# A change to a kernel

A Trainium2 kernel in raw Bass. Each change is traced through the code before it is run; then its result is given, and at the end why.

## The inputs

From the reference program:

~~~python
D_MODEL = 1024
BATCH = 1
SEQ = 256
DEPTH = 1
HEAD_DIM = 128
N_HEADS_MOBA = 8
N_HEADS_GDN = 8
MOBA_WIDTH = N_HEADS_MOBA * HEAD_DIM
GDN_WIDTH = N_HEADS_GDN * HEAD_DIM
MOBA_BLOCK = 256
MOBA_TOPK = 3
MOBA_Q_CHUNK = 32
GDN_CHUNK = 64
CONV_WIDTH = 4
ROPE_THETA = 10000.0
D_FF = -(-8 * D_MODEL // (3 * 256)) * 256
PLE_DIM = 256
EPS = 1e-6
IN_SIZES = (MOBA_WIDTH, MOBA_WIDTH, MOBA_WIDTH, 3 * GDN_WIDTH, GDN_WIDTH,
            N_HEADS_GDN, N_HEADS_GDN, D_MODEL, D_MODEL)
IN_SPLITS = tuple(int(s) for s in np.cumsum(IN_SIZES)[:-1])
IN_WIDTH = int(sum(IN_SIZES))
DEPTH_2 = 2
GRID_W = 64
CTX_LEN = 256
N_MOD = 6
SSD_HEADS = 16
SSD_HEAD_DIM = 64
SSD_INNER = SSD_HEADS * SSD_HEAD_DIM
SSD_GROUPS = 4
SSD_STATE = 128
SSD_CONV = 5
SSD_CHUNK = 128
SSD_BC = SSD_GROUPS * SSD_STATE
SSD_CONV_DIM = SSD_INNER + 2 * SSD_BC
SSD_STATE_COLS = SSD_CONV_DIM + 2 * SSD_HEADS
CF_CH = 1024
CF_KERNEL = 31
AB_IN = SSD_INNER + SSD_STATE_COLS + 2 * CF_CH
HG_HEADS = 8
def setup_inputs(seed=0):
    out = dict(first_inputs(seed))
    for name, value in second_inputs(seed + 1).items():
        if name != "x":
            out[name + "_2"] = value
    return out
def setup_inputs(seed=0):
    import zlib
    import numpy as np
    out = dict(_drawn_inputs(seed))
    spreads = {}
    factors = {'ctx_2': 4.794,
     'c_ctx_2': 3.672,
     'ssd_conv_b_2': 8.0,
     'ssd_d_2': 7.697,
     'ssd_norm_g_2': 3.192,
     'cf_dw_b_2': 8.0,
     'cf_ln_g_2': 4.587,
     'cf_ln_b_2': 27.106,
     'hg_lb_2': 21.544,
     'hg_norm_g_2': 3.378}
    for name, (base, spread) in spreads.items():
        noise = np.random.default_rng([zlib.crc32(name.encode()), seed]).standard_normal(out[name].shape)
        drawn = base * np.exp(spread * noise) if base else spread * noise
        out[name] = jnp.asarray(drawn.astype(out[name].dtype))
    for name, factor in factors.items():
        out[name] = (out[name] * factor).astype(out[name].dtype)
    return out
~~~

## The kernel

This version passes the check below. Parts that the changes do not touch are left out, as marked.

~~~python
from contextlib import ExitStack, contextmanager
from dataclasses import dataclass
import numpy as np
import concourse.bass as bass
from concourse import mybir
F32 = mybir.dt.float32
I32 = mybir.dt.int32
ALU = mybir.AluOpType
ACT = mybir.ActivationFunctionType
AX = mybir.AxisListType
P = 128
D = 1024
DC = D // P
SEQ = 256
EPS = 1e-6
# ... lines 16 to 19 left out
SLOTS = 6
WIDE = 256
SLOT = 2048
S_HEADS, S_HD, S_GROUPS = 16, 64, 4
# ... lines 24 to 30 left out
AHEAD = 10
# ... lines 32 to 54 left out
        self.last = [max(n for n, item in enumerate(self.item) if item[0] == slot) for slot in range(self.loop_slot)]
# ... lines 56 to 59 left out
        S = self.static
# ... lines 61 to 70 left out
def constant_table():
# ... lines 72 to 108 left out
    c["before"] = np.tile((k[None, :] < k[:, None]).astype(f).reshape(1, 16), (P, 1))
# ... lines 110 to 138 left out
def vector_plan():
    pieces, cols, tile, row = [], {}, 0, 0
    for name, n in VECTORS:
        cols[name] = []
        done = 0
# ... lines 144 to 152 left out
PIECES, COLS, VTILES = vector_plan()
class Signal:
    def __init__(self, sem):
        self.sem, self.n = sem, 0
    def by(self, instruction):
        instruction.then_inc(self.sem, 1)
        self.n += 1
    def wait(self, engine):
        engine.wait_ge(self.sem, self.n)
    def link(self, engine, instruction):
        self.by(instruction)
        self.wait(engine)
class Past:
    def __init__(self):
        self.held, self.sems, self.stages = ExitStack(), [], 0
# ... lines 168 to 182 left out
def stage(nc, *names):
    held = ExitStack()
    sems = [held.enter_context(nc.semaphore(f"{n}_{PAST.stages % 2}")) for n in names]
    with nc.Block() as block:
        @block.gpsimd
        def _(pool):
            PAST.clear(pool)
        yield (block, *sems)
    PAST.replace(held, sems)
class Feed:
    def __init__(self, nc, hold):
        self.buf = hold(nc.sbuf_tensor("weights", [P, SLOTS, SLOT], F32))
        self.loaded = [hold(nc.semaphore(f"weights_loaded{s}")) for s in range(SLOTS)]
        self.plans = []
        self.at = 0
        self.issued = 0
        self.taken = 0
        self.left = SLOTS
    def plan(self, iterations, per, source):
        assert iterations == 1 or per % SLOTS == 0
        self.plans.append((iterations, per, source))
    def load(self, sp, src, shift=0):
        slot = self.issued % SLOTS
        k, n = src.shape[1], src.shape[2]
        dst = self.buf[:, slot, 0:k * n].rearrange("p (k n) -> p k n", k=k)
        sp.dma_start(dst, src).then_inc(self.loaded[slot], 16)
        self.issued += 1
    def arrive(self, pe, shape, rounds=0):
        slot = self.taken % SLOTS
        pe.wait_ge(self.loaded[slot], 16 * (self.taken // SLOTS + 1) + 16 * rounds)
        self.taken += 1
        k, n = shape
        return self.buf[:, slot, 0:k * n].rearrange("p (k n) -> p k n", k=k)
    def first(self, sp, units):
# ... lines 217 to 222 stand in the diff
            self.load(sp, source(0, j))
        base = self.issued - min(SLOTS, per)
        if iterations == 1:
            for j in range(SLOTS, per):
                if before:
                    before(sp, 0, j)
                sp.wait_ge(matmuls_done, done[j - SLOTS])
                self.load(sp, source(0, j))
        else:
            with sp.Fori(0, iterations - 1) as i:
                for j in range(per):
                    if before:
                        before(sp, i + 1, j)
                    back = j + per - SLOTS
                    if back < per:
                        sp.wait_ge(matmuls_done, i * per_iteration + done[back])
                    else:
                        sp.wait_ge(matmuls_done, (i + 1) * per_iteration + done[back - per])
                    self.load(sp, source(i + 1, j))
            self.issued += per * (iterations - 2)
        def used_up(back):
            sp.wait_ge(matmuls_done, (back // per) * per_iteration + done[back % per])
        self.run_ahead(sp, self.issued - base, used_up, most_ahead)
    def rest(self, sp):
        _, per, source = self.plans[self.at]
# ... lines 248 to 250 left out
    def run_part(self, sp, matmuls_done, first, last, most_ahead=SLOTS):
        _, per, source = self.plans[self.at]
# ... lines 253 to 255 left out
        if last == per:
            self.run_ahead(sp, per, lambda back: sp.wait_ge(matmuls_done, back + 1), most_ahead)
    def run_ahead(self, sp, units, used_up, most=SLOTS):
        self.at += 1
        self.left = SLOTS
        if self.at < len(self.plans):
            _, per, source = self.plans[self.at]
# ... lines 263 to 268 left out
class Kit:
    def __init__(self, nc, hold):
        self.nc = nc
        self.const = hold(nc.sbuf_tensor("const", [P, KEPT_WORDS], F32))
        self.const_first = None
        self.vec = hold(nc.sbuf_tensor("vec", [P, VTILES * P], F32))
        self.bank = [hold(nc.psum_tensor(f"bank{b}", [P, 512], F32)) for b in range(8)]
        self.feed = Feed(nc, hold)
        self.tensors = 0
        self.small = {}
        self.small_loaded = hold(nc.semaphore("small_loaded"))
        self.rest_loaded = hold(nc.semaphore("rest_loaded"))
        self.token_rows = nc.dram_tensor("token_rows", (MOST_ROWS, D), F32, kind="Internal").ap()
        self.row_back = [hold(nc.semaphore(f"row_back{b}")) for b in range(2 * (2 * SEQ // P))]
        self.rows_back = 0
        self.rows_zeroed = hold(nc.semaphore("token_rows_zeroed"))
        self.ahead_loaded = [hold(nc.semaphore(f"ahead_loaded{a}")) for a in range(AHEAD)]
        self.ahead_loads = [0] * AHEAD
        self.mods_done = hold(nc.semaphore("mods_done"))
    def sb(self, name, shape):
        self.tensors += 1
        return self.nc.sbuf_tensor(f"{name}_{self.tensors}", shape, F32)
    def wait_small(self, engine):
        engine.wait_ge(self.small_loaded, 16 * len(self.small))
    def c(self, name, rows=P):
        at, n = CONST_AT[name]
        if name in FIRST_BLOCK_ONLY:
            return self.const_first[0:rows, at - KEPT_WORDS:at - KEPT_WORDS + n]
        return self.const[0:rows, at:at + n]
    def col(self, name, k=0):
        at = COLS[name][k]
        return self.vec[:, at:at + 1]
    def cols(self, name, k, n):
        at = COLS[name][k]
        assert COLS[name][k + n - 1] == at + n - 1
        return self.vec[:, at:at + n]
def turn(kit, groups):
    nc = kit.nc
    with stage(nc, "turned", "copied_v", "copied_a") as (block, turned, copied_v, copied_a):
        @block.tensor
        def _(pe):
            for n, (sources, _) in enumerate(groups):
# ... lines 311 to 317 left out
                last.then_inc(turned, 1)
        @block.vector
        def _(dve):
            for n, (sources, dst) in list(enumerate(groups))[0::2]:
                dve.wait_ge(turned, n + 1)
                total = sum(s.shape[0] for s in sources)
# ... lines 324 to 328 left out
        def _(act):
            for n, (sources, dst) in list(enumerate(groups))[1::2]:
                act.wait_ge(turned, n + 1)
                total = sum(s.shape[0] for s in sources)
# ... lines 333 to 335 left out
                act.copy(dst, src).then_inc(copied_a, 1)
# ... lines 337 to 339 left out
class NormTail:
    SIGNALS = ("norm_scaled", "norm_by_a", "norm_by_v")
    def __init__(self, kit, x, root, parts, whole, by_vector):
        self.kit = kit
        self.x, self.root, self.parts, self.whole = x, root, parts, whole
        self.biased = parts[0][3] is not None
        self.by_vector = by_vector if self.biased else tuple(range(DC))
    def bind(self, scaled, by_a, by_v):
        self.scaled, self.by_a, self.by_v = scaled, by_a, by_v
    def alike(self, out, ap):
        return ap.rearrange("p (r w) -> p r w", w=GRID_W) if len(out.shape) == 3 else ap
    def vector(self, dve):
        for c in range(DC):
            if not self.biased:
                for (sl, out, gain, _, _) in self.parts:
                    dve.scalar_tensor_tensor(out(c), self.x[:, c, sl], gain(c), self.root[:, sl], ALU.mult, ALU.mult).then_inc(self.by_v, 1)
                continue
            if self.whole is not None:
                dve.tensor_tensor(self.whole(c), self.x[:, c, :], self.root, ALU.mult).then_inc(self.scaled, len(self.parts))
# ... lines 359 to 366 left out
    def scalar(self, act):
        for c in range(DC):
            if c in self.by_vector:
                continue
            act.wait_ge(self.scaled, len(self.parts) * (c + 1))
            for (sl, out, gain, bias, _) in self.parts:
                act.activation(out(c), out(c), ACT.Identity, bias=bias(c), scale=gain(c)).then_inc(self.by_a, 1)
# ... lines 374 to 381 left out
def rmsnorm(kit, x, parts, tiles=DC, width=D, loads=None, prepare=None, root_bank=1, tail=False, whole=None, by_vector_last=(3, 7)):
    nc = kit.nc
    T = x.shape[2]
    FOURTH = T // 4
# ... lines 386 to 388 left out
    with ExitStack() as mem:
        sq = mem.enter_context(kit.sb("squares", [P, tiles, T]))
        rstd = mem.enter_context(kit.sb("rstd", [P, FOURTH]))
# ... lines 392 to 394 left out
        with stage(nc, "squared_a", "squared_v", "summed", "mean_ready", "root_ready", "inverted", "spread", "scaled", "v") as (
                block, squared_a, squared_v, summed, mean_ready, root_ready, inverted, spread, scaled, vsem):
            total, root = kit.bank[0][:, 0:FOURTH], kit.bank[root_bank][:, 0:T]
# ... lines 398 to 475 left out
    feed = kit.feed
    done, n = [], 0
# ... lines 478 to 482 left out
    def tensor(pe, ready, evacuated):
        n = 0
        for w in widths:
            unit = feed.arrive(pe, (ktiles, w))
            for m in range(w // P):
                if n >= 4:
                    pe.wait_ge(evacuated, n - 3)
                for k in range(ktiles):
                    last = pe.matmul(kit.bank[n % 4][:, 0:T], unit[:, k, m * P:(m + 1) * P], x(k),
                                     start=k == 0, stop=k == ktiles - 1)
                last.then_inc(ready, 1)
                n += 1
    def drain(eng, ready, evacuated, step, between=None):
# ... lines 496 to 503 left out
    feed = kit.feed
    done, n = [], 0
# ... lines 506 to 508 left out
    bank = lambda n: kit.bank[banks[n % len(banks)]][:, 0:T]
    def sync(sp, ready):
        feed.run(sp, ready, done)
    def tensor(pe, ready, evacuated):
        n = 0
        for w in widths:
            unit = feed.arrive(pe, (ktiles, w))
            for m in range(w // P):
                if n >= len(banks):
                    pe.wait_ge(evacuated, n - len(banks) + 1)
                for k in range(ktiles):
                    last = pe.matmul(bank(n), unit[:, k, m * P:(m + 1) * P], x(k), start=k == 0, stop=k == ktiles - 1)
                last.then_inc(ready, 1)
                n += 1
                yield n
    return sync, tensor, bank, done[-1]
def project(kit, x, ktiles, T, widths, evacuate, engine="vector", before=None):
# ... lines 526 to 543 left out
class LateNorm:
    SIGNALS = ("late_gained", "late_squared_a", "late_squared_v", "late_summed", "late_mean", "late_root", "late_inverted", "late_spread",
               "late_copied", "late_normed")
    def __init__(self, kit, mem, x, gain, gained, normed, sum_bank, root_bank):
        self.kit, self.x, self.gain, self.gained, self.normed = kit, x, gain, gained, normed
        T = x.shape[2]
        self.fourth = T // 4
        self.squares = mem.enter_context(kit.sb("squares", [P, DC, T]))
        self.rstd = mem.enter_context(kit.sb("rstd", [P, T // 4]))
        self.root = mem.enter_context(kit.sb("root", [P, T]))
        self.total, self.spread_out = kit.bank[sum_bank][:, 0:T // 4], kit.bank[root_bank][:, 0:T]
    def bind(self, gained, squared_a, squared_v, summed, mean, rooted, inverted, spread, copied, normed):
        self.gained_ready, self.squared_a, self.squared_v, self.summed, self.mean = gained, squared_a, squared_v, summed, mean
        self.rooted, self.inverted, self.spread, self.copied, self.normed_ready = rooted, inverted, spread, copied, normed
    def scalar(self, act):
        act.activation(self.rstd[:, 0:1], self.kit.c("ones")[:, 0:1], ACT.Sqrt)
        for c in range(0, DC, 2):
            act.activation(self.squares[:, c, :], self.x[:, c, :], ACT.Square).then_inc(self.squared_a, 1)
        act.wait_ge(self.mean, 1)
        act.activation(self.rstd[:, :], self.rstd[:, :], ACT.Sqrt).then_inc(self.rooted, 1)
        act.wait_ge(self.spread, 1)
        act.copy(self.root[:, :], self.spread_out).then_inc(self.copied, 1)
# ... lines 566 to 598 left out
    feed = kit.feed
    with ExitStack() as mem:
        norm = LateNorm(kit, mem, h, gain, gained, normed, 4, 5)
# ... lines 602 to 638 left out
def project_down(kit, x, T, unit_ktiles, evacuate, zero, engine="vector", before=None):
    nc = kit.nc
    feed = kit.feed
    units = len(unit_ktiles)
# ... lines 643 to 682 left out
        sq = mem.enter_context(kit.sb("head_squares", [P, pairs, 512]))
# ... lines 684 to 733 left out
    sync, tensor, bank, tiles = projection
    assert pairs == 4 and tiles == 6
    with ExitStack() as mem:
        sq = mem.enter_context(kit.sb("head_squares", [P, pairs, 512]))
# ... lines 738 to 809 left out
def softplus(kit, x, out, n, beside=None):
# ... lines 811 to 965 left out
    sync, tensor, bank, tiles = projection
# ... lines 967 to 971 left out
        sq = mem.enter_context(kit.sb("head_squares", [P, 2, 512]))
# ... lines 973 to 1047 left out
    sync, tensor, bank, tiles = projection
# ... lines 1049 to 1188 left out
MOD_CHUNKS = ((0, 1), (2, 3), (4, 5, 6), (7, 8), (9, 10, 11))
def modulation_chunk(kit, pe, used, b, bank):
    units = [kit.feed.arrive(pe, (DC, WIDE)) for _ in range(2)]
    at = (b % 4) * P
# ... lines 1193 to 1203 left out
    sums = kit.bank[1][:, 0:16].rearrange("p (t n) -> p t n", t=2)
    totals = kit.bank[1][:, 16:24]
    cond, staged, chunks = kit.cond, kit.staged, MOD_CHUNKS[0]
# ... lines 1207 to 1290 left out
        at, attn = new("a_t", 2), new("attn_t", 2)
        flat = lambda ap: ap.rearrange("p h n -> p (h n)")
        turn(kit, [([kT(h, t) for h in range(4)], flat(ktok[:, t])) for t in range(2)]
             + [([v1(h, t) for h in range(4)], flat(vtok[:, t])) for t in range(2)])
# ... lines 1295 to 1438 left out
        vn0, nw, s1, vn1 = pm[:, 0], pm[:, 1], d[:, 0], d[:, 1]
# ... lines 1440 to 1482 left out
PLE_PAIR = 4
# ... lines 1484 to 1490 left out
    feed = kit.feed
    done, m = [], 0
# ... lines 1493 to 1495 left out
    first = 2 * PLE_PAIR
    done.insert(first, first + 3)
    FOURTH = T // 4
    with ExitStack() as mem:
        sg = mem.enter_context(kit.sb("silu_gate", [P, 2, T]))
        norm = LateNorm(kit, mem, h, gain, gained, normed, 6, 7)
        rstd = mem.enter_context(kit.sb("rstd", [P, FOURTH]))
        total, root = kit.bank[6][:, 0:FOURTH], kit.bank[4][:, 0:T]
# ... lines 1504 to 1666 left out
        name, first, count, tile, row = PIECES[0]
# ... lines 1668 to 1691 left out
    def scalar(act):
        for name, first, count, tile, row in PIECES[1:]:
            act.dma_start(rows[row:row + count, tile, :], rows_of(name, inp[name])[first:first + count]).then_inc(kit.rest_loaded, 16)
        for name, (tensor, src) in small.items():
            act.dma_start(tensor[:, :, :] if len(tensor.shape) == 3 else tensor[:, :], src).then_inc(kit.small_loaded, 16)
        act.wait_ge(kit.rest_loaded, 16 * (len(PIECES) - 1 + 3))
# ... lines 1698 to 1771 left out
    gate, up, down = kpn(inp["w_ffn_gate"][0]), kpn(inp["w_ffn_up"][0]), kpn(inp["w_ffn_down"][0])
# ... lines 1773 to 1777 left out
T2 = 2 * SEQ
CTX, LAT = slice(0, SEQ), slice(SEQ, T2)
AB_Z, AB_XBC, AB_DT, AB_V, AB_G, AB_END = 0, 1024, 3072, 3104, 4128, 5152
# ... lines 1781 to 1789 left out
    rows, at = (4 * P, 4 * P * (j % 2)) if j < 4 else (2 * P, 2 * P * (j - 4))
# ... lines 1791 to 1801 left out
    units = even_units(ab)
# ... lines 1803 to 1814 left out
    base = kit.cols("mod_b_2", layer * 48, 48).rearrange("p (q b g) -> p q b g", q=3, g=4)
    with stage(kit.nc, "turned", "v") as (block, turned, vsem):
# ... lines 1817 to 1832 left out
        for who in range(2):
            v.by(dve.scalar_tensor_tensor(out[:, :, who], mod[:, 8 * scale_at:8 * scale_at + 8, who], 1.0, g, ALU.add, ALU.mult))
    return program
class Made:
    def __init__(self):
        self.order, self.n = {}, 0
    def add(self, job):
        self.n += 1
        self.order[job] = self.n
    def after(self, job):
        return self.order[job]
# ... lines 1844 to 1846 left out
    units = [ab[:, :, base + WIDE * j:base + WIDE * (j + 1)] for j in range(4) for base in (AB_G, AB_V)]
    for i in range(EVEN_PAIRS):
        at = AB_XBC + WIDE * i if i < 8 else AB_Z + WIDE * (i - 8)
# ... lines 1850 to 1853 left out
    feed = kit.feed
# ... lines 1855 to 1862 left out
    made = Made()
# ... lines 1864 to 1875 left out
        mean, rstd = sg[:, 0, :], sg[:, 1, :]
# ... lines 1877 to 2011 left out
                    act.wait_ge(made_sem, made.after(("gate", c)))
# ... lines 2013 to 2040 left out
    units = [kit.feed.arrive(pe, (DC, WIDE)) for _ in range(2)]
# ... lines 2042 to 2047 left out
def ssd(kit, inp, hn, xbc, z, out, cond, mod):
    nc = kit.nc
    feed = kit.feed
# ... lines 2051 to 2053 left out
    with ExitStack() as mem:
        y = hn.rearrange("p c t -> p (c t)").rearrange("p (t d) -> p t d", t=NT)
        with ExitStack() as m2:
# ... lines 2057 to 2123 left out
            with ExitStack() as m3:
# ... lines 2125 to 2127 left out
                with stage(nc, "cb_ready", "cb_copied", "rows_ready", "args_ready", "exp_ready", "m_ready", "xdt_ready",
# ... lines 2129 to 2202 left out
                    def _(act):
                        def exps(q):
# ... lines 2205 to 2207 left out
                            act.copy(cb[:, q % 2, :], kit.bank[q % 2][:, 0:P]).then_inc(cb_copied, 1)
# ... lines 2209 to 2216 left out
                        for q, (t, g) in enumerate(steps):
# ... lines 2218 to 2220 left out
                            act.copy(y[:, t, g * 256:(g + 1) * 256], kit.bank[6 + q % 2][:, 0:256]).then_inc(y_copied, 1)
            with ExitStack() as m3:
# ... lines 2223 to 2226 left out
                base = kit.cols("mod_b_2", 48, 48).rearrange("p (q b g) -> p q b g", q=3, g=4)
# ... lines 2228 to 2230 left out
                copies = lambda q: 2 + q
                with stage(nc, "xe_ready", "s_ready", "off_ready", "off_read", "state_ready", "v", "y_added", "staged_copied", "turned", "columns_made") as (
                        block, xe_ready, s_ready, off_ready, off_read, state_ready, vsem, y_added, staged_copied, turned, columns_made):
# ... lines 2234 to 2239 left out
                    def _(pe):
# ... lines 2241 to 2263 left out
                        def turn_mod(q):
                            pe.wait_ge(staged_copied, copies(q))
                            for b in range(4):
                                last = pe.transpose(mod_bank[:, b * P:(b + 1) * P], staged[:, b * P:(b + 1) * P], kit.c("ident"))
                            last.then_inc(turned, 1)
# ... lines 2269 to 2281 left out
                    def _(act):
                        act.copy(staged[:, 0:2 * P], kit.bank[6][:, 256:512]).then_inc(staged_copied, 1)
                        act.copy(staged[:, 2 * P:4 * P], mod_bank[:, 256:512]).then_inc(staged_copied, 1)
                        for q in (1, 2):
                            act.wait_ge(kit.mods_done, 2 * 4 * (q + 1))
                            act.wait_ge(turned, q)
                            act.copy(staged, mod_bank[:, :]).then_inc(staged_copied, 1)
                    @block.vector
                    def _(dve):
                        v = Signal(vsem)
# ... lines 2292 to 2298 left out
                        def columns(q):
                            dve.wait_ge(turned, q + 1)
# ... lines 2301 to 2305 left out
                        for n, (d, k, t) in enumerate(order):
                            if n + 1 < len(order):
                                x_to_end(n + 1)
                            if k:
                                for b in range(2):
                                    dve.wait_ge(off_ready, half_at(n, b) + 1)
                                    dve.tensor_tensor(by_head(tmp[:, b, :]), by_head(off_bank(n, b)[:, :]),
                                                      spread(eac[:, t, 16 * d + 8 * b:16 * d + 8 * b + 8], 8), ALU.mult).then_inc(off_read, 1)
# ... lines 2314 to 2317 left out
                            if k < NT - 1:
                                dve.wait_ge(s_ready, n + 1)
                                if k:
                                    v.link(dve, dve.tensor_tensor(by_head(state[:, d, :]), by_head(state[:, d, :]),
                                                                  spread(etot[:, t, 16 * d:16 * d + 16], 16), ALU.mult))
                                for b in range(2):
                                    s, ps = state[:, d, b * 512:(b + 1) * 512], kit.bank[2 * (n % 2) + b][:, :]
                                    last = dve.tensor_tensor(s, s, ps, ALU.add) if k else dve.tensor_copy(s, ps)
                                    if b == 0:
                                        v.by(last)
                                last.then_inc(state_ready, 1)
                                v.wait(dve)
                                dve.wait_ge(state_ready, n + 1)
                            if k:
# ... lines 2332 to 2436 stand in the diff
    with ExitStack() as mem:
        new = lambda name, *shape: mem.enter_context(kit.sb(name, [P, *shape]))
        rw, rb = kit.small["router_w"], kit.small["router_b"]
        score, sel, pick = new("scores", NT, 16), new("selection", NT * 4, 4), new("pick", NT * 4, 4)
        gt, ge = new("greater", NT * 4, 4, 4), new("greater_equal", NT * 4, 4, 4)
        gs, gp, den = new("group_score", NT * 4), new("group_pick", NT * 4), new("weight_sum", NT)
        chosen = new("chosen", NT, 16)
        home = new("home_row", NT, 16)
        weights, places, totals, key, part, high, low = share
        flat = lambda ap: ap.rearrange("p a b -> p (a b)")
        ps = kit.bank[0][:, 0:NT * 16].rearrange("p (t n) -> p t n", t=NT)
        def ranks(dve, v, s, G, rank):
# ... lines 2449 to 2454 left out
            v.by(dve.tensor_tensor(ge[:, 0:G], ge[:, 0:G], table("before"), ALU.mult))
# ... lines 2456 to 2460 left out
        with stage(nc, "quartered", "quarters_copied", "scored", "sigmoid_ready", "turned", "copied", "v", *norm.SIGNALS) as (
                block, quartered, quarters_copied, scored, sigmoid_ready, turned, copied, vsem, *norm_signals):
            norm.bind(*norm_signals)
            @block.tensor
            def _(pe):
                kit.wait_small(pe)
                for k in range(DC):
                    g, first = k % 4, k - (k % 4 == 3)
# ... lines 2469 to 2472 left out
                for n, (t, c) in enumerate(groups):
# ... lines 2474 to 2482 left out
                    last.then_inc(turned, 1)
                keep_busy(kit, pe, 3, 6)
            @block.scalar
            def _(act):
                norm.scalar(act)
                act.wait_ge(scored, 1)
                act.activation(score[:, :, :], ps, ACT.Sigmoid).then_inc(sigmoid_ready, 1)
                for n, (t, c) in enumerate(groups):
                    act.wait_ge(turned, n + 1)
                    act.copy(tokens[:, t, c * P:(c + 4) * P], kit.bank[2 + n % 4][:, :]).then_inc(copied, 1)
            @block.vector
            def _(dve):
                v = Signal(vsem)
# ... lines 2496 to 2514 left out
        with stage(nc, "counted", "v") as (block, counted, vsem):
            before = kit.bank[0][:, 0:NT * 16].rearrange("p (t n) -> p t n", t=NT)
            total = kit.bank[1][:, 0:16]
# ... lines 2518 to 2527 left out
            def _(dve):
                v = Signal(vsem)
# ... lines 2530 to 2550 left out
def list_overflow(kit, dve, v, T, layer, totals, rank, slot_expert, member, part, overflow, is_final, table):
    extra, over, start, upto, loop_expert, loop_block, above, after, final_block, at_final = overflow
# ... lines 2553 to 2568 left out
    v.link(dve, dve.tensor_tensor_scan(upto[:, :], kit.c("ones")[:, 0:16], start[:, :], 0.0, ALU.mult, ALU.add))
# ... lines 2570 to 2600 left out
def load_first_ahead(kit, inp, layer, ahead, at):
    def loads(sp):
        for a in at:
            load_ahead(kit, sp, ahead, a, first_unit(inp, layer, SLOTS + a))
    return loads
# ... lines 2606 to 2609 left out
class Ring:
    def __init__(self, kit, ahead, plan, unit_loaded, over_loaded):
        self.kit, self.feed, self.ahead, self.plan = kit, kit.feed, ahead, plan
        self.unit_loaded, self.over_loaded = unit_loaded, over_loaded
        self.slot = [(kit.feed.taken + j) % SLOTS for j in range(SLOTS)]
        self.before = [n - 1 for n in kit.ahead_loads]
        self.units = SLOTS * plan.loop_slot
        self.final = self.units + SLOTS
        self.end = self.final + SLOTS * plan.finals
        self.size = SLOTS + AHEAD
        assert self.size >= 2 * SLOTS and self.end - self.final <= self.size
        self.frees_loop = self.final - 1 - self.size
        final_places = {u % self.size for u in range(self.final, self.end)}
        self.after_loop = [place for place in (u % self.size for u in range(self.units, self.final)) if place not in final_places]
# ... lines 2624 to 2692 left out
def experts(kit, T, table, share, tokens, add, inp, layer, places_of, ahead, spare, by_products=None, output=None):
    nc = kit.nc
    NT = T // P
    HALF, FOURTH = D // 2, DC // 2
    plan = SLOT_PLANS[layer]
    S, b_loop = plan.static, plan.static % 2
# ... lines 2699 to 3125 left out
                def gate(n, b, r, up_done):
                    dve.wait_ge(silu_ready, n + 1)
                    dve.wait_ge(*up_done)
                    dve.tensor_tensor(hidden[:, 0:4 * r], sg[:, 0:4 * r], up_bank[b][:, 0:4 * r], ALU.mult).then_inc(hidden_ready, 1)
# ... lines 3130 to 3283 left out
def hgrn2(kit, x2, hn, out, norm):
    nc = kit.nc
    feed = kit.feed
    C = 64
# ... lines 3288 to 3291 left out
    with ExitStack() as mem:
# ... lines 3293 to 3310 left out
        with stage(nc, "tile_ready", "evacuated", "shifted", "lower_exp", "f_ready", "log_ready", "rel_ready", "exp_ready",
# ... lines 3312 to 3500 left out
            def _(pe):
# ... lines 3502 to 3504 left out
                def v_unit(u):
                    unit = feed.arrive(pe, (DC, WIDE))
# ... lines 3507 to 3514 left out
                units = {}
# ... lines 3516 to 3529 left out
                def transposes_scores(n):
# ... lines 3531 to 3540 left out
                    for c in range(NCH):
                        for half in range(2):
                            first, many = (0, C) if half == d else (half * H2, H2)
# ... lines 3544 to 3594 left out
def second_block(kit, inp, x2, out_dram):
    nc = kit.nc
    with ExitStack() as mem:
        new = lambda name, *shape: mem.enter_context(kit.sb(name, [P, *shape]))
        cond, mod, mod_later = kit.cond, kit.mod, new("mod_later", 48, 2)
        gain = new("mod_gain", DC, 2)
        m = lambda v, c, who: mod[:, 8 * v + c, who:who + 1]
        hn = new("hn", DC, T2)
        gn = lambda who: (lambda c: gain[:, c, who:who + 1])
        def norm_both(scale_at, name, shift_at, loads=None):
            return rmsnorm(kit, x2, [(CTX, lambda c: hn[:, c, CTX], gn(0), lambda c: m(shift_at, c, 0), None),
                                     (LAT, lambda c: hn[:, c, LAT], gn(1), lambda c: m(shift_at, c, 1), None)], loads=loads,
                           prepare=gains(kit, mod, scale_at, name, 0, gain), root_bank=7, tail=True, whole=lambda c: hn[:, c, :])
        norm = norm_both(1, "norm_mix_g_2", 0)
        of_layer = mem.enter_context(ExitStack())
        held = of_layer.enter_context(kit.sb("even_mixer_then_weights_ahead", [P, HELD]))
        ahead = held[:, 0:AHEAD * SLOT].rearrange("p (a n) -> p a n", a=AHEAD)
# ... lines 3612 to 3628 stand in the diff
                ("route_weights", (NT, 16)), ("route_places", (NT, 16)), ("expert_total", (16,)), ("expert_key", (16,)),
                ("row_parts", (NT, 2, 16)), ("higher_row", (NT,)), ("lower_row", (NT,)))]
            return (share, *[of_layer.enter_context(nc.sbuf_tensor(f"{name}_{NT}", [P, *shape], I32))
                             for name, shape in (("row_of_token", (2, NT)), ("slot_table", (TABLE,)))])
        share, places_of, table = routed(T2 // P)
        route(kit, inp, hn[:, :, :], T2, share, tokens, places_of, norm)
        def add_both(e, who, c, ps):
            return e.scalar_tensor_tensor(x2[:, c, (CTX, LAT)[who]], ps, m(5, c, who), x2[:, c, (CTX, LAT)[who]], ALU.mult, ALU.add)
        experts(kit, T2, table, share, tokens, add_both, inp, 0, places_of, ahead, hn, BY_PRODUCTS)
        of_layer.close()
        mod = mod_later
        turned_out = lambda ap: ap.rearrange("p (w r) -> p r w", r=ROWS)
        turned_in = lambda ap: ap.rearrange("p (r w) -> p r w", w=GRID_W)
        norm = rmsnorm(kit, x2, [(CTX, lambda c: hn[:, c, CTX], gn(0), lambda c: m(0, c, 0), None),
                                 (LAT, lambda c: turned_out(hn[:, c, LAT]), gn(1), lambda c: m(0, c, 1), None)],
# ... lines 3644 to 3647 left out
        ahead = of_layer.enter_context(kit.sb("weights_ahead", [P, AHEAD, SLOT]))
        def residual(e, s, c, ps):
            x = turned_in(x2[:, c, LAT])
            return e.scalar_tensor_tensor(x, turned_out(ps), m(2, c, 1), x, ALU.mult, ALU.add)
        project(kit, lambda k: o[:, k, :], DC, SEQ, [WIDE] * 4, residual, before=load_first_ahead(kit, inp, 1, ahead, range(AHEAD)))
        x = x2[:, :, LAT]
        norm = rmsnorm(kit, x, [(slice(0, SEQ), lambda c: hn[:, c, 0:SEQ], gn(1), lambda c: m(3, c, 1), None)],
                       prepare=gains(kit, mod, 4, "norm_ffn_g_2", 1, gain), root_bank=7, tail=True, whole=lambda c: hn[:, c, 0:SEQ])
# ... lines 3656 to 3659 left out
        experts(kit, SEQ, table, share, tokens, None, inp, 1, places_of, ahead, hn, output=TokenOutput(
            x=x, gate=lambda c: m(5, c, 1), weight=lambda c: kit.col("final_norm_g_2", c), x_rows=[x2[:, 4 * t:4 * t + 4, CTX] for t in range(SEQ // P)],
            weight_row=flat[:, 0:D], roots=flat[:, D:D + SEQ // P], dram=out_dram[0]))
        of_layer.close()
def build(nc, inp, const, out):
    with ExitStack() as mem:
# ... lines 3666 to 3680 left out
        x2 = mem.enter_context(kit.sb("x_both", [P, DC, 2 * SEQ]))
# ... lines 3682 to 3718 left out
~~~

## The check

Each version is built for the chip and then run in the instruction-level simulator with its race detector on. The run must end, and the outputs must be finite and agree with the reference within bounds. A version can fail by a data race, a semaphore race, a deadlock, NaN or inf, wrong values, a read of memory that it has not written, or a refusal by the build. The simulator fills memory that was never written with NaN and refuses most reads of bytes that still belong to an earlier tile.

## Change 1, to the kernel above

~~~diff
--- before.py
+++ after.py
@@ -217,6 +217,11 @@
         _, per, source = self.plans[0]
         for j in units:
             self.load(sp, source(0, j))
+    def unit_at(self, taken, shape):
+        k, n = shape
+        return self.buf[:, taken % SLOTS, 0:k * n].rearrange("p (k n) -> p k n", k=k)
+    def seen(self, engine, taken):
+        engine.wait_ge(self.loaded[taken % SLOTS], 16 * (taken // SLOTS + 1))
     def run(self, sp, matmuls_done, done, per_iteration=0, before=None, most_ahead=SLOTS):
         iterations, per, source = self.plans[self.at]
         for j in range(self.left, min(SLOTS, per)):
@@ -2332,105 +2337,223 @@
                                 dve.wait_ge(y_added, half_at(n, 1) + 1)
                             if n in turned_at:
                                 columns(turned_at[n])
-def even_output(kit, y, xbc, z, so, cf, residual, loads):
+class SevenProducts:
+    SIGNALS = ("product_ready", "product_copied", "sums_made", "added", "unit_added")
+    ORDER = ("p1", "p2", "p5", "p6", "p7", "p3", "p4")
+    def __init__(self, kit, operands, units_of_operand, banks, weight_sums, copies):
+        self.kit, self.feed, self.operands, self.per = kit, kit.feed, operands, units_of_operand
+        self.units = units_of_operand * len(operands)
+        self.banks, self.weight_sums, self.copies = banks, weight_sums, copies
+        self.first_taken = kit.feed.taken
+        self.made = Made()
+        for u in range(self.units):
+            for job in self.sum_jobs(u):
+                self.made.add(job)
+    def bind(self, product_ready, product_copied, sums_made, added, unit_added):
+        self.product_ready, self.product_copied, self.sums_made, self.unit_added = product_ready, product_copied, sums_made, unit_added
+        self.added = Signal(added)
+    def sum_jobs(self, u):
+        if u % self.per:
+            return [("s1", u), ("s3", u), ("s2", u), ("s4", u)]
+        o = u // self.per
+        return [("t1", o), ("s1", u), ("t2", o), ("s2", u), ("t3", o), ("s3", u), ("s4", u), ("t4", o)]
+    def done(self, u, product="p4"):
+        return 7 * u + self.ORDER.index(product) + 1
+    def bank(self, u, product, n):
+        return self.banks[(self.done(u, product) - 1) % len(self.banks)][:, 0:n]
+    def tensor(self, pe, u, beside=None):
+        unit = self.feed.arrive(pe, (DC, WIDE))
+        x, t = self.operands[u // self.per]
+        n = x.shape[2] // 2
+        HALF = DC // 2
+        s1, s2, s4 = self.weight_sums(u)
+        def product(name, w, moving):
+            before = self.done(u, name) - len(self.banks)
+            if before > 0:
+                pe.wait_ge(self.product_copied, before)
+            for k in range(HALF):
+                last = pe.matmul(self.bank(u, name, n), w[:, k, :], moving[:, k, :], start=k == 0, stop=k == HALF - 1)
+            last.then_inc(self.product_ready, 1)
+            if beside and name in beside:
+                beside[name]()
+        product("p1", unit[:, 0:HALF, 0:P], x[:, 0:HALF, 0:n])
+        product("p2", unit[:, HALF:DC, 0:P], x[:, HALF:DC, 0:n])
+        pe.wait_ge(self.sums_made, self.made.after(("s1", u)))
+        product("p5", s1, t[0])
+        pe.wait_ge(self.sums_made, self.made.after(("s2", u)))
+        product("p6", s2, t[1])
+        pe.wait_ge(self.sums_made, self.made.after(("s3", u)))
+        product("p7", unit[:, 0:HALF, P:2 * P], t[2])
+        pe.wait_ge(self.sums_made, self.made.after(("s4", u)))
+        product("p3", s4, x[:, HALF:DC, n:2 * n])
+        pe.wait_ge(self.sums_made, self.made.after(("t4", u // self.per)))
+        product("p4", unit[:, HALF:DC, P:2 * P], t[3])
+    def scalar(self, act, u):
+        if u >= 2:
+            act.wait_ge(self.unit_added, u - 1)
+        for name in self.ORDER:
+            copy = self.copies(u, self.ORDER.index(name))
+            act.wait_ge(self.product_ready, self.done(u, name))
+            act.copy(copy, self.bank(u, name, copy.shape[1])).then_inc(self.product_copied, 1)
+    def vector_sums(self, dve, u):
+        unit = self.feed.unit_at(self.first_taken + u, (DC, WIDE))
+        x, t = self.operands[u // self.per]
+        n = x.shape[2] // 2
+        HALF = DC // 2
+        s1, s2, s4 = self.weight_sums(u)
+        a11, a12 = unit[:, 0:HALF, 0:P], unit[:, HALF:DC, 0:P]
+        a21, a22 = unit[:, 0:HALF, P:2 * P], unit[:, HALF:DC, P:2 * P]
+        b11, b12, b21, b22 = x[:, 0:HALF, 0:n], x[:, 0:HALF, n:2 * n], x[:, HALF:DC, 0:n], x[:, HALF:DC, n:2 * n]
+        sums = {"s1": (s1, a21, a22, ALU.add, None), "s2": (s2, s1, a11, ALU.subtract, "s1"), "s3": (a21, a11, a21, ALU.subtract, "s1"),
+                "s4": (s4, a12, s2, ALU.subtract, "s2"), "t1": (t[0], b12, b11, ALU.subtract, None), "t2": (t[1], b22, t[0], ALU.subtract, "t1"),
+                "t3": (t[2], b22, b12, ALU.subtract, None), "t4": (t[3], b21, t[1], ALU.subtract, "t2")}
+        self.feed.seen(dve, self.first_taken + u)
+        if u >= 2:
+            dve.wait_ge(self.product_ready, self.done(u - 2))
+        for name, at in self.sum_jobs(u):
+            out, a, b, op, needs = sums[name]
+            if needs:
+                dve.wait_ge(self.sums_made, self.made.after((needs, at)))
+            dve.tensor_tensor(out, a, b, op).then_inc(self.sums_made, 1)
+    def vector_tiles(self, dve, u, add):
+        p1, p2, p5, p6, p7, p3, p4 = [self.copies(u, q) for q in range(7)]
+        added = self.added
+        dve.wait_ge(self.product_copied, self.done(u, "p6"))
+        added.by(dve.tensor_tensor(p6, p6, p1, ALU.add))
+        base = added.n
+        added.by(add(dve, 0, 0, p1))
+        added.by(add(dve, 1, 1, p5))
+        dve.wait_ge(self.product_copied, self.done(u, "p7"))
+        dve.wait_ge(added.sem, base)
+        added.by(dve.tensor_tensor(p7, p7, p6, ALU.add))
+        dve.wait_ge(added.sem, base + 2)
+        added.by(dve.tensor_tensor(p5, p5, p6, ALU.add))
+        added.by(add(dve, 0, 0, p2))
+        dve.wait_ge(added.sem, base + 3)
+        added.by(add(dve, 1, 1, p7))
+        added.by(add(dve, 1, 0, p7))
+        dve.wait_ge(added.sem, base + 4)
+        added.by(add(dve, 0, 1, p5))
+        dve.wait_ge(self.product_copied, self.done(u, "p4"))
+        dve.wait_ge(added.sem, base + 7)
+        added.by(add(dve, 1, 0, p4))
+        dve.wait_ge(added.sem, base + 9)
+        add(dve, 0, 1, p3).then_inc(self.unit_added, 1)
+def even_output(kit, y, xbc, z, so, cf, hn, add, loads):
     nc = kit.nc
     feed = kit.feed
     FOURTH = T2 // 4
-    tiles, HALF = 2 * DC, DC // 2
+    units, HALF = DC, DC // 2
     with ExitStack() as mem:
-        sq = mem.enter_context(kit.sb("squares", [P, DC, T2]))
-        rstd = mem.enter_context(kit.sb("rstd", [P, FOURTH]))
-        with stage(nc, "turned", "skipped", "gated", "squared", "summed", "mean_ready", "root_ready", "inverted", "spread", "scaled", "ready", "evacuated", "v") as (
-                block, turned, skipped, gated, squared, summed, mean_ready, root_ready, inverted, spread, scaled, ready, evacuated, vsem):
-            turn_bank = lambda c: kit.bank[4 + c % 4]
-            total, root = kit.bank[4][:, 0:FOURTH], kit.bank[5][:, 0:T2]
+        cf_sums = mem.enter_context(kit.sb("operand_sums", [P, 4, HALF, SEQ]))
+        weight_sums = mem.enter_context(kit.sb("weight_sums", [P, 2, 3, HALF, P]))
+        squares = hn
+        so_sums = hn.rearrange("p c t -> p (c t)").rearrange("p (q c t) -> p q c t", q=4, c=HALF)
+        spare = xbc[:, 8:16, :].rearrange("p c t -> p (c t)")
+        copies = spare[:, 0:14 * SEQ].rearrange("p (b q t) -> p b q t", b=2, q=7)
+        rstd = kit.cond[:, :, :].rearrange("p k n -> p (k n)")[:, 0:FOURTH]
+        seven = SevenProducts(kit, [(cf, [cf_sums[:, q] for q in range(4)]), (so, [so_sums[:, q] for q in range(4)])], units // 2,
+                              kit.bank[0:5], lambda u: [weight_sums[:, u % 2, q] for q in range(3)],
+                              lambda u, q: copies[:, u % 2, q, :])
+        with stage(nc, "turned", "skipped", "gated", "squared", "summed", "mean_ready", "root_ready", "inverted", "spread", "scaled", *seven.SIGNALS) as (
+                block, turned, skipped, gated, squared, summed, mean_ready, root_ready, inverted, spread, scaled, *signals):
+            seven.bind(*signals)
+            turn_bank = lambda c: kit.bank[5 + c % 3]
+            total, root = kit.bank[6][:, 0:FOURTH], kit.bank[5][:, 0:T2]
             @block.sync
             def _(sp):
                 feed.rest(sp)
                 sp.wait_ge(gated, DC)
                 loads(sp)
-                feed.run(sp, ready, [2 * j + 2 for j in range(tiles // 2)])
+                feed.run(sp, seven.product_ready, [seven.done(u) for u in range(units)])
             @block.tensor
             def _(pe):
                 def turns(first):
                     for c in range(first, first + HALF):
-                        if c >= HALF:
-                            pe.wait_ge(skipped, c - HALF + 1)
+                        if c >= 3:
+                            pe.wait_ge(skipped, c - 2)
                         for t in range(T2 // P):
                             last = pe.transpose(turn_bank(c)[:, t * P:(t + 1) * P], y[:, t, c * P:(c + 1) * P], kit.c("ident"))
                         last.then_inc(turned, 1)
-                def project_tile(n, unit, x, after_scaling=False):
-                    if n >= 4:
-                        pe.wait_ge(evacuated, n - 3)
-                    for k in range(DC):
-                        if after_scaling:
-                            pe.wait_ge(scaled, k + 1)
-                        last = pe.matmul(kit.bank[n % 4][:, 0:T2], unit[:, k, (n % 2) * P:(n % 2 + 1) * P], x(k), start=k == 0, stop=k == DC - 1)
-                    last.then_inc(ready, 1)
                 def sums():
                     pe.wait_ge(skipped, DC)
                     for c in range(DC):
                         pe.wait_ge(squared, c + 1)
                         for g in range(4):
-                            last = pe.matmul(total[32 * g:32 * g + 32, :], kit.c("ones")[:, 0:32], sq[:, c, g * FOURTH:(g + 1) * FOURTH],
+                            last = pe.matmul(total[32 * g:32 * g + 32, :], kit.c("ones")[:, 0:32], squares[:, c, g * FOURTH:(g + 1) * FOURTH],
                                              start=c == 0, stop=c == DC - 1)
                     last.then_inc(summed, 1)
                 def spread_roots():
                     pe.wait_ge(inverted, 1)
                     for g in range(4):
                         last = pe.matmul(root[:, g * FOURTH:(g + 1) * FOURTH], kit.c("ident")[:, 32 * g:32 * g + 1].broadcast_to([P, P]),
-                                         rstd[:, :], start=True, stop=True)
+                                         rstd, start=True, stop=True)
                     last.then_inc(spread, 1)
-                beside = {0: lambda: turns(HALF), 1: sums, 2: spread_roots}
                 turns(0)
-                for n in range(tiles):
-                    if n % 2 == 0:
-                        unit = feed.arrive(pe, (DC, WIDE))
-                    if n < DC:
-                        project_tile(n, unit, lambda k: cf[:, k, :])
-                    else:
-                        project_tile(n, unit, lambda k: so[:, k, :], n == DC)
-                    if n in beside:
-                        beside[n]()
+                seven.tensor(pe, 0)
+                turns(HALF)
+                seven.tensor(pe, 1)
+                sums()
+                seven.tensor(pe, 2, {"p6": spread_roots})
+                seven.tensor(pe, 3)
+                pe.wait_ge(scaled, DC)
+                for u in range(units // 2, units):
+                    seven.tensor(pe, u)
             @block.scalar
             def _(act):
                 act.activation(rstd[:, 0:1], kit.c("ones")[:, 0:1], ACT.Sqrt)
-                for c in range(DC):
+                seven.scalar(act, 0)
+                act.wait_ge(turned, DC)
+                for c in range(HALF):
                     act.wait_ge(gated, c + 1)
-                    act.activation(sq[:, c, :], so[:, c, :], ACT.Square).then_inc(squared, 1)
+                    act.activation(squares[:, c, :], so[:, c, :], ACT.Square).then_inc(squared, 1)
+                seven.scalar(act, 1)
+                for c in range(HALF, DC):
+                    act.wait_ge(gated, c + 1)
+                    act.activation(squares[:, c, :], so[:, c, :], ACT.Square).then_inc(squared, 1)
                 act.wait_ge(mean_ready, 1)
-                act.activation(rstd[:, :], rstd[:, :], ACT.Sqrt).then_inc(root_ready, 1)
+                act.activation(rstd, rstd, ACT.Sqrt).then_inc(root_ready, 1)
+                for u in range(2, units):
+                    seven.scalar(act, u)
             @block.vector
             def _(dve):
-                v = Signal(vsem)
-                def skip_and_gate(first):
+                def skip(first):
                     for c in range(first, first + HALF):
                         dve.wait_ge(turned, c + 1)
                         dve.scalar_tensor_tensor(so[:, c, :], xbc[:, c, :], kit.col("ssd_d_2", c), turn_bank(c)[:, :], ALU.mult, ALU.add).then_inc(skipped, 1)
+                def gate(first):
                     for c in range(first, first + HALF):
                         dve.wait_ge(skipped, c + 1)
                         dve.tensor_tensor(so[:, c, :], so[:, c, :], z[:, c, :], ALU.mult).then_inc(gated, 1)
-                def add(n):
-                    dve.wait_ge(ready, n + 1)
-                    if n >= DC:
-                        dve.wait_ge(evacuated, n - DC + 1)
-                    residual(dve, v, n % DC, kit.bank[n % 4][:, 0:T2]).then_inc(evacuated, 1)
-                skip_and_gate(0)
-                add(0)
-                skip_and_gate(HALF)
-                add(1)
+                def tiles(u):
+                    if u >= units // 2:
+                        dve.wait_ge(seven.unit_added, u - units // 2 + 1)
+                    seven.vector_tiles(dve, u, lambda e, tile, who, ps: add(e, (2 * u + tile) % DC, who, ps))
+                seven.vector_sums(dve, 0)
+                skip(0)
+                gate(0)
+                seven.vector_sums(dve, 1)
+                tiles(0)
+                skip(HALF)
+                gate(HALF)
+                seven.vector_sums(dve, 2)
+                tiles(1)
                 dve.wait_ge(summed, 1)
-                dve.tensor_scalar(rstd[:, :], total, 1.0 / D, EPS, ALU.mult, ALU.add).then_inc(mean_ready, 1)
+                dve.tensor_scalar(rstd, total, 1.0 / D, EPS, ALU.mult, ALU.add).then_inc(mean_ready, 1)
                 dve.wait_ge(root_ready, 1)
-                dve.reciprocal(rstd[:, :], rstd[:, :]).then_inc(inverted, 1)
-                add(2)
+                dve.reciprocal(rstd, rstd).then_inc(inverted, 1)
+                seven.vector_sums(dve, 3)
                 dve.wait_ge(spread, 1)
                 dve.wait_ge(gated, DC)
                 dve.wait_ge(squared, DC)
                 for c in range(DC):
                     dve.scalar_tensor_tensor(so[:, c, :], so[:, c, :], kit.col("ssd_norm_g_2", c), root, ALU.mult, ALU.mult).then_inc(scaled, 1)
-                for n in range(3, tiles):
-                    add(n)
+                tiles(2)
+                dve.wait_ge(scaled, DC)
+                for u in range(3, units):
+                    if u + 1 < units:
+                        seven.vector_sums(dve, u + 1)
+                    tiles(u)
 def route(kit, inp, hn, T, share, tokens, places_of, norm):
     nc = kit.nc
     NT = T // P
@@ -3612,17 +3735,18 @@
         tiles = lambda at, n: held[:, at:at + n * T2].rearrange("p (c t) -> p c t", c=n)
         xbc, z, so = tiles(0, 16), tiles(16 * T2, DC), tiles(24 * T2, DC)
         line = held[:, 32 * T2:HELD].rearrange("p (c n) -> p c n", c=DC)
-        free_early = 24 * T2 // SLOT
+        used_late = range(8 * T2 // SLOT, 16 * T2 // SLOT)
+        free_early = [a for a in range(24 * T2 // SLOT) if a not in used_late]
         with ExitStack():
             cf = line[:, :, 0:T2]
             even_projections(kit, hn[:, :, :], line, xbc, z, so, norm)
             ssd(kit, inp, hn[:, :, :], xbc, z, so, cond, mod_later)
-            def residual(e, s, c, ps):
-                s.by(e.scalar_tensor_tensor(x2[:, c, CTX], ps[:, CTX], m(2, c, 0), x2[:, c, CTX], ALU.mult, ALU.add))
-                return e.scalar_tensor_tensor(x2[:, c, LAT], ps[:, LAT], m(2, c, 1), x2[:, c, LAT], ALU.mult, ALU.add)
+            def add(e, c, who, ps):
+                half = x2[:, c, (CTX, LAT)[who]]
+                return e.scalar_tensor_tensor(half, ps, m(2, c, who), half, ALU.mult, ALU.add)
             y = hn[:, :, :].rearrange("p c t -> p (c t)").rearrange("p (t d) -> p t d", t=T2 // P)
-            even_output(kit, y, xbc, z, so, cf, residual, load_first_ahead(kit, inp, 0, ahead, range(free_early)))
-        norm = norm_both(4, "norm_ffn_g_2", 3, load_first_ahead(kit, inp, 0, ahead, range(free_early, AHEAD)))
+            even_output(kit, y, xbc, z, so, cf, hn[:, :, :], add, load_first_ahead(kit, inp, 0, ahead, free_early))
+        norm = norm_both(4, "norm_ffn_g_2", 3, load_first_ahead(kit, inp, 0, ahead, [a for a in range(AHEAD) if a not in free_early]))
         tokens = of_layer.enter_context(kit.sb("moe_tokens", [P, T2 // P, D]))
         def routed(NT):
             share = [of_layer.enter_context(kit.sb(name, [P, *shape])) for name, shape in (
~~~

### Trace

1. The diff, hunk by hunk.
 - `Feed` gains `unit_at` and `seen`: a view of a weight slot, and a wait on `loaded[slot]`, usable from another engine.
 - `SevenProducts` is new. It issues seven half-size products per weight unit, with semaphores `product_ready`, `product_copied`, `sums_made`, `added` and `unit_added`.
 - `even_output`: products in banks 0-4, turns in banks 5-7, `total` in bank 6, `root` in bank 5. `squares` and `so_sums` live in `hn`, `copies` in `xbc[:, 8:16]`, `rstd` in `kit.cond`. New tensors are `operand_sums` and `weight_sums`.
 - `second_block`: `residual` becomes `add`, and the early loads exclude `used_late`.

2. Algebra. Are the seven products and four outputs right? With A from the weights and B from x: s1=A21+A22, s2=s1-A11, s3=A11-A21, s4=A12-s2; t1=B12-B11, t2=B22-t1, t3=B22-B12, t4=B21-t2. The products are p1=A11B11, p2=A12B21, p5=s1t1, p6=s2t2, p7=s3t3, p3=s4B22, p4=A22t4. The tiles collect C11=p1+p2, C22=p5+(p7+p6+p1), C21=(p7+p6+p1)+p4, C12=(p5+p6+p1)+p3. This is Winograd's form with t4's sign turned, so p4 is added. n=256 splits tokens exactly at CTX/LAT, so `who` matches the column half. The values agree.

3. In-place s3. `"s3": (a21, a11, a21, ...)` overwrites the weight slot. Could s1 read a21 afterwards? s3 carries `"s1"` as its need, so it waits `sums_made`. No product reads raw a21; p7 reads it after `after(("s3", u))`. Other needs: s2 on s1, s4 on s2, t2 on t1, t4 on t2. `Made` counts 8 jobs at u=0, then 4 each for u=1..3 (20), 8 at u=4 (28); DVE calls run u=0,1,2,3,4..7, the same order.

4. Weight slot reload. `feed.run(sp, seven.product_ready, [seven.done(u)...])` gives 7, 14, ..., 56. Unit 6 waits for 7, which is p4 of unit 0. Before it PE waited on s4 and t4, hence all DVE reads and the s3 write. `seen` uses the `arrive` formula with the same `taken`, as `first_taken` is recorded before the stage's arrivals. Can a later DMA satisfy that wait? The next load of the slot needs all products of u, hence u's sums, so only one load per slot is in flight.

5. PSUM banks. `self.banks[(done-1) % 5]`: u=0 uses 0,1,2,3,4,0,1; u=1 starts at bank 2. The wait `done - 5` requires the previous tenant's copy: p3 of u=0 (6) waits 1, p1 of u=1 (8) waits 3, the last (56) waits 51. Each product occupies 256 fp32 words, under one bank. One accumulation group lives in a bank at a time, so start flags do not clear another group's bits.
 Turns use 5,6,7,5,6,7,5,6; c waits `skipped` c-2, exactly the previous tenant. `sums` waits `skipped` 8 before bank 6; `spread_roots` follows into bank 5. Its four pieces write disjoint columns, each complete at once, so clearing bits loses nothing.

6. `hn` holds y, then squares, then so_sums. Does a square overwrite y before transposition? `act.wait_ge(turned, DC)` stands before the first square. Does so_sums overwrite squares still read by PE? `vector_sums(4)` comes at loop u=3, after `dve.wait_ge(summed, 1)`, whose increment rides the last sum matmul. It reads `so` after `dve.wait_ge(scaled, DC)`. PE waits `scaled` too before unit 4. Closed.

7. `copies`: 14*256=3584 words of the 4096 in xbc[8:16]; skip reads only c 0..7. `held` words 4096..8191 are ahead slots 2 and 3, and `used_late` is range(2, 4). Early loads go to 0,1,4,5, namely xbc[0:8] and z; `sp.wait_ge(gated, DC)` follows every skip and gate. Slots 2,3,6..9 wait for the norm's stage. All ten are loaded once, on per-slot semaphores.

8. Copy buffers: act at u>=2 waits `unit_added` u-1, so tiles(u-2) is finished. Within a tile, base=9u+1: +1 add p1, +2 add p5, +3 p7, +4 p5, +5 add p2, +6 and +7 the p7 adds, +8 add p5, +9 add p4. The in-place p5 waits base+2, after its reader; p7 readers wait +3, p5's next reader +4, p4's add +7, p3's add +9. C11's second add stands behind the base+2 wait. At u>=4 the same x2 tile is met again and `unit_added` u-3 is awaited. Every update is ordered, including on the same Vector queue, where the Trainium skill's VectorE page warns that back-to-back dependent operations need a semaphore.

9. weight_sums: u>=2 waits `product_ready` done(u-2), so PE finished with that half. operand_sums is written at u=0 only.

10. Deadlock by hand. PE turns c0..3 (c3 needs skipped 1), unit 0, then c4..6 need skipped 2..4 and c7 needs 5. DVE: sums(0), skip, gate, sums(1), tiles(0) needing copied 7. Act's scalar(0) precedes its `turned` wait, so tiles(0) completes; skip c4 needs turned 5, then c7 is freed. Unit 1 needs copies from scalar(1), which follows four squares on gated 1..4, already met. tiles(1) then completes, act squares 4..7, PE sums, DVE writes mean, act takes the root, DVE inverts.
 Unit 2 stops after p6 for `inverted`. Are its first four products free? done 15..18 need copied 10..13, given by scalar(1). sums(3) waits 14, already passed. Then spread, scaling, tiles(2). Unit 3 needs scalar(2), which needs unit_added 1. At u=4, sums(4) needs 21 and scalar(4) needs unit_added 3. At the end, scalar(7) needs unit_added 6 from tiles(5), and no sums(8) is asked for. The order drains.

11. `rstd` in `kit.cond`, 128 words. Its shape lies in left-out lines, as do any later uses of cond; printed lines show it handed only to `ssd`, which ends before this stage. The warm-up write of column 0 precedes `squared`, hence `summed` and DVE's write.

12. Operands: copies, sums and x2 are fp32 SBUF; act reads PSUM; no DVE operation takes two PSUM inputs. Space changes by 16+12-16.5 KiB, about 11.5 KiB more. The total cannot be formed; `moe_tokens` (16 KiB) is not yet allocated, which is favourable but not proof. Sixteen stage semaphores replace thirteen.

13. Weighing. No fault follows from the printed lines. The riskiest access is the reuse of `hn` for squares and so_sums, closed by `act.wait_ge(turned, DC)` and `dve.wait_ge(summed, 1)`. The residual risk is the unseen width of cond and the space total. The forecast is that the version passes.

Verdict before the run: it passes the check (chance of passing: 84 in 100).

### Result

The version passed the check. It also gave the right result on a Trainium2 chip.

## Why change 1 passed

A near version failed with a data race:

~~~text
PsumBankConflict: PSUM bank conflict (core 0): Activation READ(bank0) and the earlier PE WRITE(bank0) both use PSUM bank 0, partitions 0-31, and nothing orders them: the earlier instruction is PE instruction #3801 and engine Activation is only synchronized with PE instructions through #3797.
Prior Instruction I-9259 :  PE Matmult out=[dt.float32@bank0_set+256:[[512, 128], [1, 256]]] in=[dt.float32@even_mixer_then_weights_ahead_84_set+20598:[[21200, 128], [1, 256]], dt.float32@weights_set+9984:[[12288, 128], [1, 128]]] start_tensor_calc=False stop_tensor_calc=True tile_size=(128, 128) tile_position=(0, 0)  update:S[product_ready_0]++1
[cut]
~~~

From that version to this one (the hunks that bear on the fault; 4 others are left out):

~~~diff
--- before.py
+++ after.py
@@ -2363,6 +2360,6 @@
     def done(self, u, product="p4"):
         return 7 * u + self.ORDER.index(product) + 1
-    def half(self, u, product):
-        return self.halves[(self.done(u, product) - 1) % len(self.halves)]
+    def bank(self, u, product, n):
+        return self.banks[(self.done(u, product) - 1) % len(self.banks)][:, 0:n]
     def tensor(self, pe, u, beside=None):
         unit = self.feed.arrive(pe, (DC, WIDE))
@@ -2372,13 +2369,9 @@
         s1, s2, s4 = self.weight_sums(u)
         def product(name, w, moving):
-            before = self.done(u, name) - 1 - len(self.halves)
-            if before >= 0:
-                last_user, last_u = self.ORDER[before % 7], before // 7
-                if last_user == "p1":
-                    pe.wait_ge(self.product_copied, last_u + 1)
-                else:
-                    pe.wait_ge(self.product_read, self.read.after((last_user, last_u)))
+            before = self.done(u, name) - len(self.banks)
+            if before > 0:
+                pe.wait_ge(self.product_copied, before)
             for k in range(HALF):
-                last = pe.matmul(self.half(u, name), w[:, k, :], moving[:, k, :], start=k == 0, stop=k == HALF - 1)
+                last = pe.matmul(self.bank(u, name, n), w[:, k, :], moving[:, k, :], start=k == 0, stop=k == HALF - 1)
             last.then_inc(self.product_ready, 1)
             if beside and name in beside:
@@ -2398,7 +2391,9 @@
     def scalar(self, act, u):
         if u >= 2:
-            act.wait_ge(self.product_read, self.read.after(("p4", u - 2)))
-        act.wait_ge(self.product_ready, self.done(u, "p1"))
-        act.copy(self.scratch(u)[0], self.half(u, "p1")).then_inc(self.product_copied, 1)
+            act.wait_ge(self.unit_added, u - 1)
+        for name in self.ORDER:
+            copy = self.copies(u, self.ORDER.index(name))
+            act.wait_ge(self.product_ready, self.done(u, name))
+            act.copy(copy, self.bank(u, name, copy.shape[1])).then_inc(self.product_copied, 1)
     def vector_sums(self, dve, u):
         unit = self.feed.unit_at(self.first_taken + u, (DC, WIDE))
@@ -2463,10 +2450,10 @@
         squares = hn
         so_sums = hn.rearrange("p c t -> p (c t)").rearrange("p (q c t) -> p q c t", q=4, c=HALF)
-        spare = xbc[:, 8:12, :].rearrange("p c t -> p (c t)")
-        copies = spare[:, 0:8 * SEQ].rearrange("p (b q t) -> p b q t", b=2, q=4)
+        spare = xbc[:, 8:16, :].rearrange("p c t -> p (c t)")
+        copies = spare[:, 0:14 * SEQ].rearrange("p (b q t) -> p b q t", b=2, q=7)
         rstd = kit.cond[:, :, :].rearrange("p k n -> p (k n)")[:, 0:FOURTH]
         seven = SevenProducts(kit, [(cf, [cf_sums[:, q] for q in range(4)]), (so, [so_sums[:, q] for q in range(4)])], units // 2,
-                              [kit.bank[h // 2][:, (h % 2) * SEQ:(h % 2 + 1) * SEQ] for h in range(10)], lambda u: [weight_sums[:, u % 2, q] for q in range(3)],
-                              lambda u: [copies[:, u % 2, q, :] for q in range(4)])
+                              kit.bank[0:5], lambda u: [weight_sums[:, u % 2, q] for q in range(3)],
+                              lambda u, q: copies[:, u % 2, q, :])
         with stage(nc, "turned", "skipped", "gated", "squared", "summed", "mean_ready", "root_ready", "inverted", "spread", "scaled", *seven.SIGNALS) as (
                 block, turned, skipped, gated, squared, summed, mean_ready, root_ready, inverted, spread, scaled, *signals):
~~~

The easiest place to break is PSUM sharing between the product matmuls and the copies that read them. Here `bank` gives each product a whole bank: `self.banks[(self.done(u, product) - 1) % len(self.banks)]` over `kit.bank[0:5]`. While Activation copies a product, PE writes the next one in another bank. PE returns to a bank only after `pe.wait_ge(self.product_copied, before)`, with `before = self.done(u, name) - len(self.banks)`.

The near version packed ten halves into five banks, `(h % 2) * SEQ`. The message's write starts at `bank0_set+256`, and of the p2 products only that of unit 0 uses that half. Its operand `weights_set+9984` is the slot at 8192 plus 1792, that is k=7 in the first 128 columns, the last matmul of p2. Activation waited for `self.done(u, "p1")`, 1, and read half 0. PE #3798 to #3801 are the four matmuls of p2, which nothing ordered against that read. The Activation instruction is not named; it is likely the p1 copy.

The deciding rule is in the Trainium skill's PSUM page and in the message: two engines conflict by bank and 32-partition quadrant, even on disjoint columns.

The trace in hindsight. The forecast was right. Step 5 decided it: the bank order 0,1,2,3,4,0,1 and the `product_copied` waits keep PE and Activation out of one bank, though it never says that disjoint columns of one bank would still conflict.

Step 8 is false in "base=9u+1": ten instructions per unit go through `added.by`, so base is 10u+1; its offsets +1 to +9 are right. Step 12 is false in "Sixteen stage semaphores": ten names plus five signals make fifteen.

Step 11 rested on left-out lines for cond, step 7 for when the norm issues its loads, and step 12 had no space total. The pass settles that the build had room and that these uses were ordered in the run.

To carry over. When a change splits matmul outputs into smaller products that another engine copies out while PE goes on, check that the product being read and the next one being written lie in different PSUM banks, not just different columns. Check too that the wait before a bank is reused counts its previous tenant's copy.
